# A change to a kernel

A Trainium2 kernel in Tile. Each change is traced through the code before it is run; then its result is given, and at the end why.

## The inputs

From the reference program:

~~~python
D_MODEL = 1024
BATCH = 1
SEQ = 512
DEPTH = 2
DEC_BATCH = 1
DEC_SEQ = 256
PAST_LEN = 128
GRID_W = 64
D_FF = 2816
N_MOD = 9
LRU_W = 384
LRU_BLOCKS = 6
LRU_BS = LRU_W // LRU_BLOCKS
LRU_C = 8.0
CONV_W = 4
RWKV_HEADS = 4
RWKV_HD = 64
RWKV_W = RWKV_HEADS * RWKV_HD
W_LORA = 64
A_LORA = 64
G_LORA = 128
RWKV_IN = 3 * RWKV_W + W_LORA + A_LORA + G_LORA
ATT_HEADS = 6
ATT_KV = 2
ATT_G = ATT_HEADS // ATT_KV
ATT_HD = 64
ATT_Q = ATT_HEADS * ATT_HD
ATT_KVW = ATT_KV * ATT_HD
Q_BLOCK = 128
ROPE_THETA = 10000.0
ROPE_PAIRS = ATT_HD // 4
D_MIX = LRU_W + RWKV_W + ATT_Q
D_IN = 2 * LRU_W + RWKV_IN + ATT_Q + 2 * ATT_KVW
NORM_EPS = 1e-6
GN_EPS = 64e-5
kernel_name = "hybrid_bidir_hymba_encoder"
~~~

The reference program's inputs, by name, type and shape:

~~~text
x_prompt: float32 [1, 512, 1024]
x_sample: float32 [1, 256, 1024]
c_prompt: float32 [1, 1024]
c_sample: float32 [1, 1024]
w_ada: float32 [2, 1024, 9216]
b_ada: float32 [2, 9216]
norm_g: float32 [2, 3, 1024]
ffn_w_in: float32 [2, 2, 1024, 5632]
ffn_w_out: float32 [2, 2, 2816, 1024]
w_mix_in: float32 [2, 1024, 2432]
w_mix_out: float32 [2, 1024, 1024]
lru_conv_w: float32 [2, 4, 384]
lru_conv_b: float32 [2, 384]
lru_w_gate_a: float32 [2, 2, 6, 64, 64]
lru_b_gate_a: float32 [2, 2, 384]
lru_w_gate_x: float32 [2, 2, 6, 64, 64]
lru_b_gate_x: float32 [2, 2, 384]
lru_lambda: float32 [2, 2, 384]
rwkv_mu: float32 [2, 1024]
rwkv_w_up: float32 [2, 2, 64, 256]
rwkv_w0: float32 [2, 2, 256]
rwkv_a_up: float32 [2, 64, 256]
rwkv_a0: float32 [2, 2, 256]
rwkv_g_up: float32 [2, 128, 256]
rwkv_k_k: float32 [2, 256]
rwkv_k_a: float32 [2, 256]
rwkv_r_k: float32 [2, 4, 64]
rwkv_ln_g: float32 [2, 256]
rwkv_ln_b: float32 [2, 256]
attn_q_norm: float32 [2, 64]
attn_k_norm: float32 [2, 64]
~~~

## The kernel

This version passes the check below. Parts that the changes do not touch are left out, as marked.

~~~python
from contextlib import ExitStack
import concourse.bass as bass
import concourse.tile as tile
from concourse import mybir
from concourse._compat import with_exitstack
F32 = mybir.dt.float32
F32R = mybir.dt.float32r
I32 = mybir.dt.int32
AF = mybir.ActivationFunctionType
ALU = mybir.AluOpType
AX = mybir.AxisListType
DM = 1024
KD = 8
SP, SS = 512, 256
T = SP + SS
SEQS = ((0, SP), (SP, SS))
DEPTH = 2
NF = 22
GROUPS = ((0, 6), (6, 6), (12, 5), (17, 5))
NORM_EPS = 1e-6
GN_EPS = 64e-5
EV = (1, 2)
DEC = 0.6065306597126334
SHUF = [i ^ 16 for i in range(32)]
P_BADA, P_NG, P_CW, P_CB, P_BA, P_BX, P_LAM = 0, 72, 96, 108, 111, 117, 123
P_MU, P_W0, P_A0, P_KK, P_KA, P_RK, P_LG, P_LB, P_QN, P_KN = 129, 137, 141, 145, 147, 149, 151, 153, 155, 156
NPRM = 157
C_ID, C_BLK, C_ONE, C_SMF, C_SMB, C_M1F, C_M1B, C_LVF, C_LVB, C_B2 = 0, 128, 256, 384, 512, 640, 672, 704, 832, 960
NCST = 962
NSLOT = (19, 19)
MAGIC = float(0x5F3759DF)
SLACK = 0.6
LOOK = 1
NW = (4, 2)
class Thread:
    def __init__(self, gen, dense, prio):
        self.gen, self.dense, self.prio = gen, dense, prio
        self.ready, self.cond, self.done = 0.0, None, False
class Sched:
    def __init__(self, ratio):
        self.t, self.threads, self.ratio, self.debt = 0.0, [], ratio, 0.0
    def spawn(self, gen, dense=False, prio=0):
        th = Thread(gen, dense, prio)
        th.ready = self.t
        self.threads.append(th)
        return th
    def step(self, th):
        try:
            r = next(th.gen)
        except StopIteration:
            th.done = True
            self.threads.remove(th)
            return
        th.cond = None
        if callable(r):
            th.cond = r
        else:
            th.ready = self.t + r
    def run(self):
        while self.threads:
            act = [th for th in self.threads if th.cond is None or th.cond()]
            assert act, "stuck"
            now = [th for th in act if th.ready <= self.t + 1e-9]
            if not now:
                self.t = min(th.ready for th in act)
                continue
            dn = sorted((th for th in now if th.dense), key=lambda h: (h.prio() if callable(h.prio) else h.prio, h.ready))
            sn = sorted((th for th in now if not th.dense), key=lambda h: (h.prio() if callable(h.prio) else h.prio, h.ready))
            t0 = self.t
            if sn and (self.debt <= SLACK or not dn):
                self.step(sn[0])
                self.debt += (self.t - t0) * self.ratio
            else:
                self.step(dn[0])
                self.debt = max(0.0, self.debt - (self.t - t0))
class Seq:
    def __init__(self, i):
        self.i = i
        self.o, self.n = SEQS[i]
        self.nch = self.n // 64
        self.nt = self.n // 128
@with_exitstack
def trunk_kernel(ctx, tc, xT, cT, wada, wfi, wfo, wmi, wmo, prm, gatew, loraw, cst, rope, scanm, outT, dbg=None):
    nc = tc.nc
    V, A, G, PE = nc.vector, nc.scalar, nc.gpsimd, nc.tensor
    sch = Sched(1.0)
    const = ctx.enter_context(tc.tile_pool(name="const", bufs=1))
    wsp = ctx.enter_context(tc.tile_pool(name="wsp", bufs=NW[0]))
    wraw = ctx.enter_context(tc.tile_pool(name="wraw", bufs=NW[1]))
    adap = ctx.enter_context(tc.tile_pool(name="ada", bufs=2))
    sl = [ctx.enter_context(tc.tile_pool(name=f"slots{i}", bufs=NSLOT[i])) for i in range(2)]
    sm = ctx.enter_context(tc.tile_pool(name="small", bufs=5))
    tiny = ctx.enter_context(tc.tile_pool(name="tiny", bufs=8))
    psd = ctx.enter_context(tc.tile_pool(name="psd", bufs=4, space=bass.MemoryType.PSUM))
    pss = ctx.enter_context(tc.tile_pool(name="pss", bufs=4, space=bass.MemoryType.PSUM))
    dram = ctx.enter_context(tc.tile_pool(name="dram", bufs=1, space=bass.MemoryType.DRAM))
    def slot(q, name, w=None, dt=F32):
        return sl[q.i].tile([128, 2, w or q.n], dt, name=name, tag="s")
    def dbank(n=512, name="db"):
        return psd.tile([128, n], F32, name=name, tag="d")
    def sbank(n=512, name="sb"):
        return pss.tile([128, n], F32, name=name, tag="m")
    def small(w, name="m"):
        t = sm.tile([128, SP + 4], F32, name=name, tag="m")
        return t[:, 0:w]
    def tn(w, name="t"):
        return tiny.tile([128, w], F32, name=name, tag="t")
    def dump(name, q, ap):
        if dbg is not None and name in dbg:
            nc.sync.dma_start(out=dbg[name][:, q.o:q.o + q.n], in_=ap)
    def mm(out, lhsT, rhs, start=True, stop=True):
        PE.matmul(out, lhsT, rhs, start=start, stop=stop, skip_group_check=True)
        k, m, n = lhsT.shape[0], lhsT.shape[-1], rhs.shape[-1]
        if rhs.dtype == F32R:
            sch.t += (n / 2.4 if n >= 256 else 213) * 1e-3
        else:
            conc = 1.0
            if m <= 32:
                conc = 4.0
            elif m <= 64:
                conc = 2.0
            sch.t += max(4 * max(n, m) / 2.4 / conc, 33.0) * 1e-3
    def trp(out, src, idn):
        PE.transpose(out, src, idn)
        sch.t += 0.11
    cs = const.tile([128, NCST], F32, name="cs")
# ... lines 127 to 134 left out
    eye32 = const.tile([128, 32], F32, name="eye32")
    for q in range(4):
        G.tensor_copy(eye32[32 * q:32 * q + 32, :], ident[32 * q:32 * q + 32, 32 * q:32 * q + 32])
    cc = const.tile([128, KD, 2], F32, name="cc")
    nc.sync.dma_start(out=cc, in_=cT)
    sc = const.tile([128, KD, 32], F32, name="sc")
    G.memset(sc, 0.0)
    th_c = const.tile([128, KD, 2], F32, name="th_c")
    A.activation(out=th_c, in_=cc, func=AF.Tanh, scale=0.5)
    V.scalar_tensor_tensor(out=th_c, in0=th_c, scalar=1.0, in1=cc, op0=ALU.add, op1=ALU.mult)
    V.tensor_scalar(sc[:, :, 0:2], th_c, 0.5, None, ALU.mult)
    pr = [const.tile([128, NPRM], F32, name=f"pr{l}") for l in range(DEPTH)]
    nc.sync.dma_start(out=pr[0], in_=prm[0])
    def new_x(q):
        q.xd = [slot(q, f"x{k}") for k in range(4)]
        q.x = [q.xd[k // 2][:, k % 2, :] for k in range(KD)]
    PS, SS_ = Seq(0), Seq(1)
    for q in (PS, SS_):
        new_x(q)
        q.osp = [dram.tile([3, 128, 2, q.n], F32, name=f"osp{q.i}{l}") for l in range(DEPTH)]
        q.xsp = [dram.tile([4, 128, 2, q.n], F32, name=f"xsp{q.i}{l}") for l in range(DEPTH)]
# ... lines 156 to 158 left out
    rp = const.tile([128, 2, SP], F32, name="rp")
    smk = const.tile([128, SP], F32, name="smk")
    gw = const.tile([128, 12, 64], F32, name="gw")
    lw = const.tile([128, 768], F32, name="lw")
    modT = [const.tile([128, 9, KD, 2], F32, name=f"mod{l}") for l in range(DEPTH)]
    scl = [const.tile([128, 3, KD, 2], F32, name=f"scl{l}") for l in range(DEPTH)]
    gat = [const.tile([128, 3, KD, 2], F32, name=f"gat{l}") for l in range(DEPTH)]
    mods_done = set()
    def ada(l, m, lat):
        ps = sbank(256, name="adaps")
        for k in range(KD):
            for jj in range(2):
                u = adap.tile([128, 512], F32, name="adaw", tag="adaw")
                nc.sync.dma_start(out=u, in_=wada[l * 9 + m, k][:, jj * 512:jj * 512 + 512])
                for j in range(2):
                    r = 64 * jj + 32 * j
                    mm(ps[r:r + 32, :], sc[:, k, :], u[:, j * 256:j * 256 + 256], start=(k == 0), stop=(k == KD - 1))
                yield lat
        t = small(256, name="adat")
        V.transpose(out=t, in_=ps)
        V.tensor_tensor(out=modT[l][:, m], in0=t.rearrange("p (a s) -> p a s", s=32)[:, :, 0:2],
                        in1=pr[l][:, P_BADA + m * 8:P_BADA + m * 8 + 8].unsqueeze(2).to_broadcast([128, KD, 2]), op=ALU.add)
        i, w = divmod(m, 3)
        if w == 1:
            V.scalar_tensor_tensor(out=scl[l][:, i], in0=modT[l][:, m], scalar=1.0,
                                   in1=pr[l][:, P_NG + i * 8:P_NG + i * 8 + 8].unsqueeze(2).to_broadcast([128, KD, 2]),
                                   op0=ALU.add, op1=ALU.mult)
        if w == 2:
            V.tensor_scalar(gat[l][:, i], modT[l][:, m], 1.0 if i == 1 else 0.25, None, ALU.mult)
        mods_done.add((l, m))
    def ada_rest():
        for l in range(DEPTH):
            for m in (1, 0, 2, 4, 3, 5, 7, 6, 8):
                if (l, m) not in mods_done:
                    yield from ada(l, m, 2.0)
    def wload(src, n):
        raw = wraw.tile([128, 1024], F32, name="wr", tag="wr")[:, :n]
        nc.sync.dma_start(out=raw, in_=src)
        hi = wsp.tile([128, 1024], F32R, name="wh", tag="wh")
        lo = wsp.tile([128, 1024], F32R, name="wl", tag="wl")
        A.activation(out=hi[:, :n], in_=raw, func=AF.Copy)
        V.tensor_tensor(out=lo[:, :n], in0=raw, in1=hi[:, :n].bitcast(F32), op=ALU.subtract)
        return hi, lo
    def weight_list():
        for l in range(DEPTH):
            for fi in range(2):
                if fi == 1:
                    for mt in range(19):
                        yield wmi[l, mt], 1024
                    for m in range(8):
                        yield wmo[l, m], 1024
                prev = None
                for f0, nf in GROUPS:
                    for p in range(f0, f0 + nf):
                        yield wfi[l, fi, 2 * p], 1024
                        yield wfi[l, fi, 2 * p + 1], 1024
                        if prev is not None:
                            for m in range(8):
                                yield wfo[l, fi, m, :, prev[0] * 128:(prev[0] + prev[1]) * 128], prev[1] * 128
                            prev = None
                    prev = (f0, nf)
                for m in range(8):
                    yield wfo[l, fi, m, :, prev[0] * 128:(prev[0] + prev[1]) * 128], prev[1] * 128
    def wget(q):
        while len(q.wq) < LOOK + 1:
            nx = next(q.wl, None)
            if nx is None:
                break
            q.wq.append(wload(*nx))
        return q.wq.pop(0)
    def mm3(out, w, xs, every):
        wh, wl = w
        nk = len(xs)
        for q, (xh, xl) in enumerate(xs):
            for i, (a, b) in enumerate(((wh, xh), (wh, xl), (wl, xh))):
                mm(out, a[:, q * 128:q * 128 + 128], b, start=(q == 0 and i == 0), stop=(q == nk - 1 and i == 2))
            if q % every == every - 1:
                yield 0.0
    def split(hi, lo, src):
        A.activation(out=hi, in_=src, func=AF.Copy)
        V.tensor_tensor(out=lo, in0=src, in1=hi.bitcast(F32), op=ALU.subtract)
    def rsqrt(out, v, n):
        sh = tiny.tile([128, n], I32, name="sh", tag="t")
        V.tensor_scalar(sh, v.bitcast(I32), 1, None, ALU.logical_shift_right)
        y = tn(n, name="y0")
        V.tensor_scalar(y.bitcast(I32), sh, -1.0, MAGIC, ALU.mult, ALU.add)
        t = tn(n, name="nt")
        for k in range(3):
            V.tensor_tensor(out=t, in0=y, in1=y, op=ALU.mult)
            V.scalar_tensor_tensor(out=t, in0=t, scalar=-0.5, in1=v, op0=ALU.mult, op1=ALU.mult)
            V.scalar_tensor_tensor(out=out if k == 2 else y, in0=t, scalar=1.5, in1=y, op0=ALU.add, op1=ALU.mult)
    def bc_rsqrt(ps, n, mul, add, clamp=None):
        nb = n // 32
        tT = small(n, name="tT")
        V.transpose(out=tT, in_=ps)
# ... lines 254 to 262 left out
        V.transpose(out=rB.rearrange("p (b i) -> p b i", i=32), in_=y.unsqueeze(2).to_broadcast([128, nb, 32]))
        return rB
    def pair(q, name):
        t = slot(q, name, dt=F32R)
        return t[:, 0, :], t[:, 1, :]
    class Norm:
        def __init__(self, q, l, i):
            self.q, self.l, self.i = q, l, i
            self.acc = None
        def add(self, m):
            q = self.q
            if m == 0:
                self.acc = slot(q, "acc")[:, 0, :]
                A.activation(out=self.acc, in_=q.x[0], func=AF.Square)
                return
            s = small(q.n, name="sq")
            A.activation(out=s, in_=q.x[m], func=AF.Square)
            (V if m == 7 else G).tensor_tensor(out=self.acc, in0=self.acc, in1=s, op=ALU.add)
        def finish(self):
            q, l, i = self.q, self.l, self.i
            ps = sbank(q.n, name="ssp")
            mm(ps, ones, self.acc)
            rB = bc_rsqrt(ps, q.n, 1.0 / DM, NORM_EPS)
            self.x = []
            for k in range(KD):
                xh, xl = pair(q, "xn")
                t = small(q.n, name="nx")
                V.tensor_tensor(out=t, in0=q.x[k], in1=rB, op=ALU.mult)
                V.tensor_scalar(t, t, scl[l][:, i, k, q.i:q.i + 1], modT[l][:, 3 * i, k, q.i:q.i + 1], ALU.mult, ALU.add)
                split(xh, xl, t)
                self.x.append((xh, xl))
            return self.x
    def out_proj(q, l, i, xs, nrm, every):
        for m in range(8):
            w = wget(q)
            ps = dbank(q.n, name="ops")
            yield from mm3(ps, w, xs, every)
            V.scalar_tensor_tensor(out=q.x[m], in0=ps, scalar=gat[l][:, i, m, q.i:q.i + 1], in1=q.x[m], op0=ALU.mult, op1=ALU.add)
            if nrm is not None:
                nrm.add(m)
    def ffn(q, l, i, xs, nrm):
        ev = EV[q.i]
        pend = None
        for gi, (f0, nf) in enumerate(GROUPS):
            at = []
            for p in range(f0, f0 + nf):
                wg = wget(q)
                if q.i == 0:
                    pg, pu = dbank(name="pg"), dbank(name="pu")
                else:
                    pb = dbank(name="pb")
                    pg, pu = pb[:, 0:SS], pb[:, SS:2 * SS]
                yield from mm3(pg, wg, xs, ev)
                wu = wget(q)
                yield from mm3(pu, wu, xs, ev)
                s0 = small(q.n, name="sg")
                A.activation(out=s0, in_=pg, func=AF.Tanh, scale=0.5)
                V.scalar_tensor_tensor(out=s0, in0=s0, scalar=1.0, in1=pg, op0=ALU.add, op1=ALU.mult)
                V.tensor_tensor(out=s0, in0=s0, in1=pu, op=ALU.mult)
                ah, al = pair(q, "an")
                split(ah, al, s0)
                at.append((ah, al))
                if pend is not None:
                    yield from pend
                    pend = None
            last = gi == len(GROUPS) - 1
            pend = out_proj(q, l, i, at, nrm if last else None, ev)
        yield from pend
    prm_d = {}
    def prep_params(l):
        p = pr[l]
        d = {}
        d["mu1"] = const.tile([128, 8], F32, name=f"mu1_{l}")
        G.tensor_scalar(d["mu1"], p[:, P_MU:P_MU + 8], -1.0, 1.0, ALU.mult, ALU.add)
        d["muh"] = const.tile([128, 8], F32, name=f"muh_{l}")
        G.tensor_scalar(d["muh"], p[:, P_MU:P_MU + 8], 0.5, None, ALU.mult)
        d["ka1"] = const.tile([128, 2], F32, name=f"ka1_{l}")
        G.tensor_scalar(d["ka1"], p[:, P_KA:P_KA + 2], -0.5, 1.0, ALU.mult, ALU.add)
        d["kah"] = const.tile([128, 2], F32, name=f"kah_{l}")
        G.tensor_scalar(d["kah"], p[:, P_KA:P_KA + 2], 0.5, None, ALU.mult)
        d["bh"] = const.tile([128, 12], F32, name=f"bh_{l}")
        G.tensor_scalar(d["bh"], p[:, P_BA:P_BA + 12], 0.5, None, ALU.mult)
        d["wah"] = const.tile([128, 8], F32, name=f"wah_{l}")
# ... lines 346 to 348 left out
        A.activation(out=ab, in_=lam, func=AF.Abs)
        e = tn(6, name="e")
        A.activation(out=e, in_=ab, func=AF.Exp, scale=-1.0)
        e2 = tn(6, name="e2")
        V.tensor_scalar(e2, e, 2.0, None, ALU.add)
        V.reciprocal(out=e2, in_=e2)
        s = tn(6, name="s_")
        V.tensor_tensor(out=s, in0=e, in1=e2, op=ALU.mult)
        s2 = tn(6, name="s2")
        V.tensor_tensor(out=s2, in0=s, in1=s, op=ALU.mult)
# ... lines 359 to 362 left out
        V.scalar_tensor_tensor(out=u, in0=u, scalar=1.0, in1=s, op0=ALU.add, op1=ALU.mult)
        r = tn(6, name="r_")
        V.tensor_scalar(r, lam, -1.0, 0.0, ALU.mult, ALU.max)
        d["sp8"] = const.tile([128, 6], F32, name=f"sp8_{l}")
        V.scalar_tensor_tensor(out=d["sp8"], in0=u, scalar=2.0, in1=r, op0=ALU.mult, op1=ALU.add)
        V.tensor_scalar(d["sp8"], d["sp8"], 4.0, None, ALU.mult)
        d["sn8"] = const.tile([128, 6], F32, name=f"sn8_{l}")
        V.tensor_scalar(d["sn8"], d["sp8"], -1.0, None, ALU.mult)
        prm_d[l] = d
    def rope_apply(q, src, name):
        n = q.n
        rot = slot(q, "rot")
        V.stream_shuffle(out=rot.rearrange("p a n -> p (a n)"), in_=src.rearrange("p a n -> p (a n)"), mask=SHUF)
        dst = slot(q, name)
        G.tensor_tensor(out=dst, in0=src, in1=rp[:, 0, 0:n].unsqueeze(1).to_broadcast([128, 2, n]), op=ALU.mult)
        V.tensor_tensor(out=rot, in0=rot, in1=rp[:, 1, 0:n].unsqueeze(1).to_broadcast([128, 2, n]), op=ALU.mult)
        V.tensor_tensor(out=dst, in0=dst, in1=rot, op=ALU.add)
        return dst
    def mix_in(q, l, xs, M):
        p, d_, n = pr[l], prm_d[l], q.n
        M.sq, M.qs, M.xc, M.gy, M.f = [], [], [], [], []
        for mt in range(19):
            w = wget(q)
            ps = dbank(n, name="mip")
            yield from mm3(ps, w, xs, EV[q.i])
            if mt < 4:
                if mt % 2 == 0:
                    s, g = slot(q, "sqz"), slot(q, "qg")
                e = mt % 2
                A.activation(out=s[:, e, :], in_=ps, func=AF.Square)
                c = P_QN if mt < 3 else P_KN
                V.tensor_scalar(g[:, e, :], ps, p[:, c:c + 1], None, ALU.mult)
                M.sq.append(s[:, e, :])
                if e == 1:
                    r = rope_apply(q, g, "qr")
                    M.qs += [r[:, 0, :], r[:, 1, :]]
            elif mt == 4:
                M.vf = small(n, name="vf")
                A.activation(out=M.vf, in_=ps, func=AF.Copy)
                M.stage = 1
            elif mt < 8:
                c = mt - 5
                zp = small(n + 3, name="zp")
                G.memset(zp[:, 0:2], 0.0)
                G.memset(zp[:, n + 2:n + 3], 0.0)
                A.activation(out=zp[:, 2:2 + n], in_=ps, func=AF.Copy)
                if c % 2 == 0:
                    xd = slot(q, "xc")
                xc = xd[:, c % 2, :]
                cw = P_CW + c * 4
                V.tensor_scalar(xc, zp[:, 0:n], p[:, cw:cw + 1], p[:, P_CB + c:P_CB + c + 1], ALU.mult, ALU.add)
                for j in range(1, 4):
                    V.scalar_tensor_tensor(out=xc, in0=zp[:, j:j + n], scalar=p[:, cw + j:cw + j + 1], in1=xc,
                                           op0=ALU.mult, op1=ALU.add)
                M.xc.append(xc)
            elif mt < 11:
                c = mt - 8
                if c == 0:
                    gd = [xd, slot(q, "gy")]
                gy = gd[0][:, 1, :] if c == 0 else gd[1][:, c - 1, :]
                yv, y2 = small(n, name="yv"), small(n, name="y2")
                A.activation(out=yv, in_=ps, func=AF.Copy)
                A.activation(out=y2, in_=ps, func=AF.Square)
                V.scalar_tensor_tensor(out=y2, in0=y2, scalar=1.0 / 0.044715, in1=yv, op0=ALU.add, op1=ALU.mult)
                A.activation(out=y2, in_=y2, func=AF.Tanh, scale=0.7978845608028654 * 0.044715)
                V.scalar_tensor_tensor(out=gy, in0=y2, scalar=1.0, in1=yv, op0=ALU.add, op1=ALU.mult)
                M.gy.append(gy)
                M.stage = 2 if mt == 10 else 1
            else:
                i = mt - 11
                zp = small(n + 2, name="zr")
                G.memset(zp[:, 0:1], 0.0)
                G.memset(zp[:, n + 1:n + 2], 0.0)
                if i % 2 == 0:
                    fd = slot(q, "f")
                ft = fd[:, i % 2, :]
                A.activation(out=zp[:, 1:1 + n], in_=ps, func=AF.Copy)
# ... lines 440 to 445 left out
                if i == 7:
                    A.activation(out=ft, in_=ft, func=AF.Tanh, scale=0.5)
                    V.tensor_scalar(ft, ft, 0.5, 0.5, ALU.mult, ALU.add)
                M.f.append(ft)
        M.stage = 3
    def attention(q, l, M):
        n, nt = q.n, q.nt
        yield lambda: M.stage >= 1
        yield 4.0
        rps = sbank(3 * nt * 2, name="rqps")
        for j in range(3):
            for t in range(nt):
                mm(rps[:, (j * nt + t) * 2:(j * nt + t) * 2 + 2], M.sq[j][:, t * 128:t * 128 + 128], blk2)
        rv = tn(6 * nt, name="rv")
        V.tensor_scalar(rv, rps, 1.0 / 64, NORM_EPS, ALU.mult, ALU.add)
        rq = sm.tile([128, 24], F32, name="rq", tag="rq", bufs=2)
        rqv = rq[:, 0:6 * nt]
        rsqrt(rqv, rv, 6 * nt)
        V.tensor_scalar(rqv, rqv, 0.125, None, ALU.mult)
        kr = M.qs[3]
        kp = sbank(n, name="kss")
        mm(kp, blk, M.sq[3])
        rB = bc_rsqrt(kp, n, 1.0 / 64, NORM_EPS)
        V.tensor_tensor(out=kr, in0=kr, in1=rB, op=ALU.mult)
        vp = sbank(n, name="vtp")
        for t in range(nt):
            trp(vp[:, t * 128:t * 128 + 128], M.vf[:, t * 128:t * 128 + 128], ident)
        M.od = [slot(q, "oa"), slot(q, "oa")]
        M.oa = [M.od[0][:, 0, :], M.od[0][:, 1, :], M.od[1][:, 0, :]]
        vt = M.od[1][:, 1, :]
        A.activation(out=vt, in_=vp, func=AF.Copy)
        M.sq = M.vf = None
        yield 4.0
        units = [(j, qt, hh) for j in range(3) for qt in range(nt) for hh in range(2)]
        st = {}
        def stA(u):
            j, qt, hh = units[u]
            b0, c0 = 64 * hh, qt * 128
            S = sbank(n, name="S")
            mm(S, M.qs[j][b0:b0 + 64, c0:c0 + 128], kr[b0:b0 + 64, :])
            mx = tn(1, name="mx")
            V.tensor_reduce(out=mx, in_=S, axis=AX.X, op=ALU.max)
# ... lines 488 to 491 left out
            ssum = tn(1, name="ssum")
            A.activation(out=Pm, in_=S, func=AF.Exp, bias=nb, scale=rq[:, c:c + 1], accum_out=ssum)
            ri = tn(1, name="ri")
            V.reciprocal(out=ri, in_=ssum)
            V.tensor_scalar(Pm, Pm, ri, None, ALU.mult)
            st[u] = Pm
        def stB(u):
            Pm = st[u]
            ptp = sbank(n, name="ptp")
            for kt in range(nt):
                trp(ptp[:, kt * 128:kt * 128 + 128], Pm[:, kt * 128:kt * 128 + 128], ident)
            PT = small(n, name="PT")
            A.activation(out=PT, in_=ptp, func=AF.Copy)
            st[u] = PT
        def stC(u):
            j, qt, hh = units[u]
            b0, c0 = 64 * hh, qt * 128
            if hh == 0:
                st["o"] = sbank(128, name="avp")
            o = st["o"]
            PT = st.pop(u)
            for kt in range(nt):
                mm(o[b0:b0 + 64, :], vt[:, kt * 128 + b0:kt * 128 + b0 + 64], PT[:, kt * 128:kt * 128 + 128],
                   start=(kt == 0), stop=(kt == nt - 1))
            if hh == 1:
                A.activation(out=M.oa[j][:, c0:c0 + 128], in_=o, func=AF.Copy)
# ... lines 518 to 526 left out
    def lru(q, l, M):
        p, d_, n = pr[l], prm_d[l], q.n
        yield lambda: M.stage >= 2
        yield 3.0
        M.ol = []
        for c in range(3):
            xc = M.xc[c]
            th_r, th_i = slot(q, "gr"), slot(q, "gi")
            for d in range(2):
                for t, g in enumerate((th_r, th_i)):
                    ps = sbank(n, name="gps")
                    for b in (0, 64):
                        mm(ps[b:b + 64, :], gw[b:b + 64, (d * 2 + t) * 3 + c, :], xc[b:b + 64, :])
                    bc = t * 6 + d * 3 + c
                    A.activation(out=g[:, d, :], in_=ps, func=AF.Tanh, bias=d_["bh"][:, bc:bc + 1], scale=0.5)
                yield 0.0
            a = slot(q, "a")
            V.scalar_tensor_tensor(out=th_i, in0=th_i, scalar=1.0, in1=xc.unsqueeze(1).to_broadcast([128, 2, n]),
                                   op0=ALU.add, op1=ALU.mult)
            for d in range(2):
                kn, kp = (d_[z][:, d * 3 + c:d * 3 + c + 1] for z in ("sn8", "sp8"))
                A.activation(out=a[:, d, :], in_=th_r[:, d, :], func=AF.Exp, bias=kn, scale=kn)
                A.activation(out=th_r[:, d, :], in_=th_r[:, d, :], func=AF.Tanh, bias=kp, scale=kp)
            for d in range(2):
                a2 = small(n, name="a2")
                G.tensor_tensor(out=a2, in0=a[:, d, :], in1=a[:, d, :], op=ALU.mult)
                V.scalar_tensor_tensor(out=th_r[:, d, :], in0=a2, scalar=1.0, in1=th_r[:, d, :], op0=ALU.add, op1=ALU.mult)
            A.activation(out=th_r, in_=th_r, func=AF.Sqrt, scale=0.25)
            V.tensor_tensor(out=th_i, in0=th_r, in1=th_i, op=ALU.mult)
            V.tensor_tensor_scan(out=th_r[:, 0, :], data0=a[:, 0, :], data1=th_i[:, 0, :], initial=0.0, op0=ALU.mult, op1=ALU.add)
            V.tensor_tensor_scan(out=th_r[:, 1, ::-1], data0=a[:, 1, ::-1], data1=th_i[:, 1, ::-1], initial=0.0,
                                 op0=ALU.mult, op1=ALU.add)
            if c % 2 == 0:
                od = slot(q, "ol")
                M.old = getattr(M, "old", []) + [od]
            o = od[:, c % 2, :]
            G.tensor_tensor(out=o, in0=th_r[:, 0, :], in1=th_r[:, 1, :], op=ALU.add)
            V.scalar_tensor_tensor(out=o, in0=o, scalar=0.5, in1=M.gy[c], op0=ALU.mult, op1=ALU.mult)
            M.ol.append(o)
            yield 5.0
    def c3(ap):
        return ap.rearrange("p (c t) -> p c t", t=64)
    def ch(t, c):
        return t[:, c * 64:c * 64 + 64]
    def tr64(out, src, b):
        mm(out, src, ident[b:b + 64, b:b + 64])
    def rwkv_pair(q, l, hp, M):
        p, n, nch = pr[l], q.n, q.nch
# ... lines 575 to 577 left out
        NC2 = 2 * nch
        kb = slot(q, "kb")
        kk, bon = kb[:, 0, :], kb[:, 1, :]
        V.tensor_scalar(kk, k, p[:, P_KK + hp:P_KK + hp + 1], None, ALU.mult)
        ksq = small(n, name="ksq")
        A.activation(out=ksq, in_=kk, func=AF.Square)
        V.scalar_tensor_tensor(out=bon, in0=r, scalar=p[:, P_RK + hp:P_RK + hp + 1], in1=k, op0=ALU.mult, op1=ALU.mult)
        cs_, at_ = slot(q, "csum"), slot(q, "aa")
        for d in range(2):
            q4 = d * 2 + hp
            up = sbank(n, name="up")
            mm(up, lw[0:64, d * 256 + hp * 128:d * 256 + hp * 128 + 128], wa[0:64, :])
            A.activation(out=cs_[:, d, :], in_=up, func=AF.Tanh, bias=d_["wah"][:, q4:q4 + 1], scale=0.5)
        ap = sbank(n, name="ap")
# ... lines 592 to 597 left out
        V.tensor_tensor_scan(out=cu[:, 0, :], data0=smk[:, 0:n], data1=cs_[:, 0, :], initial=0.0, op0=ALU.mult, op1=ALU.add)
        V.tensor_tensor_scan(out=cu[:, 1, ::-1], data0=smk[:, 0:n], data1=cs_[:, 1, ::-1], initial=0.0, op0=ALU.mult, op1=ALU.add)
        Pt = sl[q.i].tile([128, 2, nch, 65], F32, name="Pt", tag="s")
        G.memset(Pt[:, 0, :, 0:1], 1.0)
        G.memset(Pt[:, 1, :, 64:65], 1.0)
        A.activation(out=Pt[:, 0, :, 1:65], in_=c3(cu[:, 0, :]), func=AF.Exp, scale=-0.5 * DEC)
        A.activation(out=Pt[:, 1, :, 0:64], in_=c3(cu[:, 1, :]), func=AF.Exp, scale=-0.5 * DEC)
        A.activation(out=cu, in_=cu, func=AF.Exp, scale=0.5 * DEC)
        yield 2.0
        kp = sbank(n, name="kkp")
        mm(kp, blk, ksq)
        rB = bc_rsqrt(kp, n, None, None, clamp=1e-24)
        V.tensor_tensor(out=kk, in0=kk, in1=rB, op=ALU.mult)
        bp = sbank(n, name="bp")
        mm(bp, blk, bon)
        V.tensor_tensor(out=bon, in0=v, in1=bp, op=ALU.mult)
        PC = sm.tile([128, 2, nch], F32, name="PC", tag="PC", bufs=2)
        G.tensor_copy(PC[:, 0, :], Pt[:, 0, :, 64])
        G.tensor_copy(PC[:, 1, :], Pt[:, 1, :, 0])
        At, Rt, Bt, Kt = (slot(q, z) for z in ("At", "Rt", "Bt", "Kt"))
        for d in range(2):
            i1, pv = ((1, 0), (0, 1))[d]
            V.scalar_tensor_tensor(out=c3(At[:, d, :]), in0=c3(kk), scalar=-1.0, in1=Pt[:, d, :, pv:pv + 64], op0=ALU.mult, op1=ALU.mult)
            G.tensor_tensor(out=c3(Rt[:, d, :]), in0=c3(r), in1=Pt[:, d, :, i1:i1 + 64], op=ALU.mult)
        V.scalar_tensor_tensor(out=Bt, in0=at_, scalar=1.0, in1=kk.unsqueeze(1).to_broadcast([128, 2, n]), op0=ALU.add, op1=ALU.mult)
        V.scalar_tensor_tensor(out=Bt, in0=Bt, scalar=0.5, in1=cu, op0=ALU.mult, op1=ALU.mult)
        V.tensor_scalar(at_, at_, d_["kah"][:, hp:hp + 1], d_["ka1"][:, hp:hp + 1], ALU.mult, ALU.add)
        G.tensor_tensor(out=at_, in0=at_, in1=k.unsqueeze(1).to_broadcast([128, 2, n]), op=ALU.mult)
        V.tensor_tensor(out=Kt, in0=at_, in1=cu, op=ALU.mult)
        yield 10.0 if q.i == 0 else 7.0
        def fl(t):
            return t.rearrange("p a n -> p (a n)")
        Af, Rf, Bf, Kf = fl(At), fl(Rt), fl(Bt), fl(Kt)
        nbk = 1 if 2 * n <= 512 else 2
        gpb = NC2 // nbk
        wb = gpb * 64
        def dsplit(t, e):
            return fl(t)[:, e * wb:e * wb + wb]
        SC = [[None, None], [None, None]]
        for h in range(2):
            b, nb = 64 * h, 64 - 64 * h
            for i, t in enumerate((Af, Rf)):
                z = slot(q, "SC")
                for e in range(nbk):
                    ps = sbank(wb, name="scps")
                    for c in range(gpb):
                        g = e * gpb + c
                        mm(ch(ps, c)[b:b + 64], ch(Bf, g)[b:b + 64], ch(t, g)[b:b + 64])
                        mm(ch(ps, c)[nb:nb + 64], ch(Kf, g)[b:b + 64], ch(t, g)[b:b + 64])
                    for d in range(2) if nbk == 1 else (e,):
                        o = d * n - e * wb
                        V.tensor_tensor(out=c3(z[:, d, :]), in0=c3(ps[:, o:o + n]),
# ... lines 650 to 652 left out
        BT, SAV = [], []
# ... lines 654 to 665 left out
        ps = sbank(n, name="vtps")
# ... lines 667 to 676 left out
        def blks():
            for h in range(2):
                for b in range(2):
                    z = 64 * h + 32 * b
                    yield h, b, slice(z, z + 32), slice(32 * b, 32 * b + 32)
        def mtile(name):
            return sm.tile([128, NC2, 32], F32, name=name, tag=f"xi{q.i}", bufs=4)
        def t32(ps):
            return ps.rearrange("p (c t) -> p c t", t=32)
        def flat(x):
            return x.rearrange("p c t -> p (c t)")
        XT, X, Y = mtile("XT"), mtile("X"), mtile("Y")
# ... lines 689 to 693 left out
        V.transpose(out=flat(X), in_=flat(XT))
# ... lines 695 to 715 left out
        ps = sbank(NC2 * 32, name="yps")
# ... lines 717 to 732 left out
        ps = sbank(NC2 * 32, name="dps")
# ... lines 734 to 748 left out
        for i in range(nch):
            gs = (i, NC2 - 1 - i)
            sel = slice(i, NC2 - i, NC2 - 1 - 2 * i)
            if i > 0:
# ... lines 753 to 756 left out
                zt = sm.tile([128, 2, 64], F32, name="zt", tag="zt", bufs=3)
# ... lines 758 to 773 left out
            if i > 0:
                spt = sm.tile([128, 2, 64], F32, name="spt", tag="spt", bufs=3)
# ... lines 776 to 805 left out
        V.tensor_reduce(out=st, in_=c3(yp), axis=AX.X, op=ALU.add)
        V.tensor_scalar(st, st, 1.0 / 64, None, ALU.mult)
        V.tensor_tensor(out=y3, in0=c3(yp), in1=st.unsqueeze(2).to_broadcast([128, nch, 64]), op=ALU.subtract)
        ys = small(n, name="ys")
        A.activation(out=ys, in_=yt, func=AF.Square)
        va = tn(nch, name="va")
        V.tensor_reduce(out=va, in_=c3(ys), axis=AX.X, op=ALU.add)
# ... lines 813 to 815 left out
        V.tensor_tensor(out=y3, in0=y3, in1=rs.unsqueeze(2).to_broadcast([128, nch, 64]), op=ALU.mult)
# ... lines 817 to 822 left out
        A.activation(out=yf, in_=yp, func=AF.Identity, bias=p[:, P_LB + hp:P_LB + hp + 1], scale=p[:, P_LG + hp:P_LG + hp + 1])
# ... lines 824 to 826 left out
        V.tensor_tensor(out=yf, in0=yf, in1=gp, op=ALU.mult)
# ... lines 828 to 831 left out
    def chainp(*gs):
        for g in gs:
            yield from g
    def layer_thread(q, th):
        P0 = q.i == 0
        def prio(v):
            th[q.i].prio = v
# ... lines 839 to 843 left out
        for m in range(KD):
            nrm.add(m)
        xs = nrm.finish()
        yield 0.0
        for l in range(DEPTH):
            n2 = Norm(q, l, 1)
            prio(1 if P0 else 2)
            yield from ffn(q, l, 0, xs, n2)
            if P0:
                pst[0] = l
            if l not in prm_d:
                prep_params(l)
                nc.sync.dma_start(out=gw, in_=gatew[l])
                nc.sync.dma_start(out=lw, in_=loraw[l])
                if l == 0:
                    nc.sync.dma_start(out=rp, in_=rope)
                    nc.sync.dma_start(out=smk, in_=scanm)
            yield lambda: (l, 3) in mods_done and (l, 4) in mods_done
            prio(0)
            yield 1.5
            xs = n2.finish()
            for k in range(4):
                nc.sync.dma_start(out=q.xsp[l][k], in_=q.xd[k])
            q.x = q.xd = None
            yield 6.0
            M = Mix()
            M.stage, M.orw = 0, []
            tl = [sch.spawn(attention(q, l, M)), sch.spawn(lru(q, l, M))]
            yield from mix_in(q, l, xs, M)
            xs = None
            n2.x = None
            yield lambda: all(t.done for t in tl)
            dump(f"att{l}", q, M.oa[0])
            dump(f"lru{l}", q, M.ol[0])
            nc.sync.dma_start(out=q.osp[l][0], in_=M.old[0])
            nc.sync.dma_start(out=q.osp[l][1][:, 0, :], in_=M.old[1][:, 0, :])
            nc.sync.dma_start(out=q.osp[l][1][:, 1, :], in_=M.oa[0])
            nc.sync.dma_start(out=q.osp[l][2][:, 0, :], in_=M.oa[1])
            nc.sync.dma_start(out=q.osp[l][2][:, 1, :], in_=M.oa[2])
            M.ol = M.oa = M.od = M.old = None
            def pairs():
                for hp in range(2):
                    yield from rwkv_pair(q, l, hp, M)
            tr = [sch.spawn(pairs())]
            yield lambda: all(t.done for t in tr)
            dump(f"rwkv{l}", q, M.orw[0])
            yield lambda: (l, 5) in mods_done
            yield 3.0
            new_x(q)
            for k in range(4):
                nc.sync.dma_start(out=q.xd[k], in_=q.xsp[l][k])
            xo = []
            od = []
            for k in range(3):
                od.append(slot(q, "ol"))
                nc.sync.dma_start(out=od[k], in_=q.osp[l][k])
            for t in [od[k // 2][:, k % 2, :] for k in range(6)] + M.orw:
                xh, xl = pair(q, "xo")
                split(xh, xl, t)
                xo.append((xh, xl))
            M = None
            n3 = Norm(q, l, 2)
            yield from out_proj(q, l, 1, xo, n3, EV[q.i])
            yield lambda: (l, 6) in mods_done and (l, 7) in mods_done
            yield 1.5
            xs = n3.finish()
            for k in range(KD):
                dump(f"xm{l}{k}", q, q.x[k])
            yield 6.0
            n1 = Norm(q, l + 1, 0) if l + 1 < DEPTH else None
            prio(3 if P0 else (lambda l=l: 2 if pst[0] > l else 4))
            yield lambda: (l, 8) in mods_done
            yield from ffn(q, l, 2, xs, n1)
            if n1 is not None:
                yield lambda: (l + 1, 0) in mods_done and (l + 1, 1) in mods_done
                prio(1 if P0 else 2)
                yield 1.5
                xs = n1.finish()
                yield 6.0
        for k in range(KD):
            nc.sync.dma_start(out=outT[k][:, q.o:q.o + q.n], in_=q.x[k])
    with tc.manual_schedule(engines={mybir.EngineType.PE}):
        for g in (ada(0, 1, 0.0), ada(0, 0, 0.0)):
            for _ in g:
                pass
        for q in (PS, SS_):
            q.wl, q.wq = weight_list(), []
        th = {}
        th[0] = sch.spawn(layer_thread(PS, th), dense=True, prio=1)
        th[1] = sch.spawn(layer_thread(SS_, th), dense=True, prio=2)
        sch.spawn(ada_rest(), prio=-1)
        sch.run()
# ... lines 936 to 952 left out
        same = r // (2 * b) == q // (2 * b)
# ... lines 954 to 971 left out
def _layout(i):
    import numpy as np
    f = {k: np.asarray(v) for k, v in i.items()}
    L = DEPTH
# ... lines 976 to 989 left out
    wmo = f["w_mix_out"][:, rows].reshape(L, KD, 128, 8, 128).transpose(0, 3, 2, 1, 4).reshape(L, 8, 128, 1024)
    def cm(a):
        return a.reshape(a.shape[0], -1, 128).transpose(0, 2, 1)
    pr = np.concatenate([
# ... lines 994 to 998 left out
        np.tile(f["attn_q_norm"], (1, 2))[:, :, None], np.tile(f["attn_k_norm"], (1, 2))[:, :, None],
# ... lines 1000 to 1014 left out
_ORDER = ["xT", "cT", "wada", "wfi", "wfo", "wmi", "wmo", "prm", "gatew", "loraw", "cst", "rope", "scanm"]
def kernel(**inputs):
# ... lines 1017 to 1024 left out
    for name in _ORDER:
        a = lay[name]
        arrays[f"in_{name}_dram"] = a
        args.append(nc.dram_tensor(f"in_{name}_dram", a.shape, _mybir.dt.from_np(a.dtype), kind="ExternalInput").ap())
    args.append(nc.dram_tensor("out_0_dram", (KD, 128, T), F32, kind="ExternalOutput").ap())
# ... lines 1030 to 1035 left out
~~~

## The check

Each version is built for the chip and then run in the instruction-level simulator with its race detector on. The run must end, and the outputs must be finite and agree with the reference within bounds. A version can fail by a data race, a semaphore race, a deadlock, NaN or inf, wrong values, a read of memory that it has not written, or a refusal by the build. The simulator fills memory that was never written with NaN and refuses most reads of bytes that still belong to an earlier tile. Tile gives a tile its slot at its first write; tiles of one tag take their slots in the order in which the code first writes them, while other ready work may be reordered; a deadlock over slots is found when the kernel is built. The race detector takes semaphore waits and drains, with what follows from them, as order. Queue order serves between TensorE's matmuls and transposes, except in the row-tile case below; on another engine it does not order a compute instruction's write after an earlier compute instruction's read, whatever the distance. It also counts as data races, when nothing orders them, two engines on one PSUM bank and 32-partition quadrant, reads included; two matmuls from different row tiles of one tiling mode into one bank and quadrant; and two Pool instructions in which different Q7 cores both read or both write the same 16 partitions, the cores being counted from each operand's start partition. A wait on an engine's compute instruction covers its earlier compute instructions. Most reads of SBUF or PSUM bytes last written under another tensor's name are refused, padding included.

## Change 1, to the kernel above

~~~diff
--- before.py
+++ after.py
@@ -30,8 +30,11 @@
 NSLOT = (19, 19)
 MAGIC = float(0x5F3759DF)
 SLACK = 0.6
-LOOK = 1
-NW = (4, 2)
+LOOK = 2
+LF = 1.6
+LA = 0.0
+NW = 8
+NR = 4
 class Thread:
     def __init__(self, gen, dense, prio):
         self.gen, self.dense, self.prio = gen, dense, prio
@@ -55,7 +58,7 @@
         if callable(r):
             th.cond = r
         else:
-            th.ready = self.t + r
+            th.ready = self.t + (r * LF + LA if r > 0 else 0.0)
     def run(self):
         while self.threads:
             act = [th for th in self.threads if th.cond is None or th.cond()]
@@ -85,8 +88,7 @@
     V, A, G, PE = nc.vector, nc.scalar, nc.gpsimd, nc.tensor
     sch = Sched(1.0)
     const = ctx.enter_context(tc.tile_pool(name="const", bufs=1))
-    wsp = ctx.enter_context(tc.tile_pool(name="wsp", bufs=NW[0]))
-    wraw = ctx.enter_context(tc.tile_pool(name="wraw", bufs=NW[1]))
+    wsp = ctx.enter_context(tc.tile_pool(name="wsp", bufs=NW))
     adap = ctx.enter_context(tc.tile_pool(name="ada", bufs=2))
     sl = [ctx.enter_context(tc.tile_pool(name=f"slots{i}", bufs=NSLOT[i])) for i in range(2)]
     sm = ctx.enter_context(tc.tile_pool(name="small", bufs=5))
@@ -191,34 +193,40 @@
             for m in (1, 0, 2, 4, 3, 5, 7, 6, 8):
                 if (l, m) not in mods_done:
                     yield from ada(l, m, 2.0)
+    def wtile(dt, name):
+        return wsp.tile([128, 512], dt, name=name, tag=name)
     def wload(src, n):
-        raw = wraw.tile([128, 1024], F32, name="wr", tag="wr")[:, :n]
+        raw = wsp.tile([128, 512], F32, name="wr", tag="wr", bufs=NR)[:, :n]
         nc.sync.dma_start(out=raw, in_=src)
-        hi = wsp.tile([128, 1024], F32R, name="wh", tag="wh")
-        lo = wsp.tile([128, 1024], F32R, name="wl", tag="wl")
+        hi, lo = wtile(F32R, "wh"), wtile(F32R, "wl")
         A.activation(out=hi[:, :n], in_=raw, func=AF.Copy)
         V.tensor_tensor(out=lo[:, :n], in0=raw, in1=hi[:, :n].bitcast(F32), op=ALU.subtract)
         return hi, lo
-    def weight_list():
+    def weight_units():
         for l in range(DEPTH):
             for fi in range(2):
                 if fi == 1:
                     for mt in range(19):
-                        yield wmi[l, mt], 1024
+                        yield wmi[l, mt]
                     for m in range(8):
-                        yield wmo[l, m], 1024
+                        yield wmo[l, m]
                 prev = None
                 for f0, nf in GROUPS:
                     for p in range(f0, f0 + nf):
-                        yield wfi[l, fi, 2 * p], 1024
-                        yield wfi[l, fi, 2 * p + 1], 1024
+                        yield wfi[l, fi, 2 * p]
+                        yield wfi[l, fi, 2 * p + 1]
                         if prev is not None:
                             for m in range(8):
-                                yield wfo[l, fi, m, :, prev[0] * 128:(prev[0] + prev[1]) * 128], prev[1] * 128
+                                yield wfo[l, fi, m, :, prev[0] * 128:(prev[0] + prev[1]) * 128]
                             prev = None
                     prev = (f0, nf)
                 for m in range(8):
-                    yield wfo[l, fi, m, :, prev[0] * 128:(prev[0] + prev[1]) * 128], prev[1] * 128
+                    yield wfo[l, fi, m, :, prev[0] * 128:(prev[0] + prev[1]) * 128]
+    def weight_list():
+        for u in weight_units():
+            n = u.shape[-1]
+            for c in range(0, n, 512):
+                yield u[:, c:min(c + 512, n)], min(512, n - c)
     def wget(q):
         while len(q.wq) < LOOK + 1:
             nx = next(q.wl, None)
@@ -226,13 +234,15 @@
                 break
             q.wq.append(wload(*nx))
         return q.wq.pop(0)
-    def mm3(out, w, xs, every):
-        wh, wl = w
+    def mm3(out, q, xs, every):
         nk = len(xs)
-        for q, (xh, xl) in enumerate(xs):
+        for k, (xh, xl) in enumerate(xs):
+            if k % 4 == 0:
+                wh, wl = wget(q)
+            c = (k % 4) * 128
             for i, (a, b) in enumerate(((wh, xh), (wh, xl), (wl, xh))):
-                mm(out, a[:, q * 128:q * 128 + 128], b, start=(q == 0 and i == 0), stop=(q == nk - 1 and i == 2))
-            if q % every == every - 1:
+                mm(out, a[:, c:c + 128], b, start=(k == 0 and i == 0), stop=(k == nk - 1 and i == 2))
+            if k % every == every - 1:
                 yield 0.0
     def split(hi, lo, src):
         A.activation(out=hi, in_=src, func=AF.Copy)
@@ -294,9 +304,8 @@
             return self.x
     def out_proj(q, l, i, xs, nrm, every):
         for m in range(8):
-            w = wget(q)
             ps = dbank(q.n, name="ops")
-            yield from mm3(ps, w, xs, every)
+            yield from mm3(ps, q, xs, every)
             V.scalar_tensor_tensor(out=q.x[m], in0=ps, scalar=gat[l][:, i, m, q.i:q.i + 1], in1=q.x[m], op0=ALU.mult, op1=ALU.add)
             if nrm is not None:
                 nrm.add(m)
@@ -306,15 +315,13 @@
         for gi, (f0, nf) in enumerate(GROUPS):
             at = []
             for p in range(f0, f0 + nf):
-                wg = wget(q)
                 if q.i == 0:
                     pg, pu = dbank(name="pg"), dbank(name="pu")
                 else:
                     pb = dbank(name="pb")
                     pg, pu = pb[:, 0:SS], pb[:, SS:2 * SS]
-                yield from mm3(pg, wg, xs, ev)
-                wu = wget(q)
-                yield from mm3(pu, wu, xs, ev)
+                yield from mm3(pg, q, xs, ev)
+                yield from mm3(pu, q, xs, ev)
                 s0 = small(q.n, name="sg")
                 A.activation(out=s0, in_=pg, func=AF.Tanh, scale=0.5)
                 V.scalar_tensor_tensor(out=s0, in0=s0, scalar=1.0, in1=pg, op0=ALU.add, op1=ALU.mult)
@@ -382,9 +389,8 @@
         p, d_, n = pr[l], prm_d[l], q.n
         M.sq, M.qs, M.xc, M.gy, M.f = [], [], [], [], []
         for mt in range(19):
-            w = wget(q)
             ps = dbank(n, name="mip")
-            yield from mm3(ps, w, xs, EV[q.i])
+            yield from mm3(ps, q, xs, EV[q.i])
             if mt < 4:
                 if mt % 2 == 0:
                     s, g = slot(q, "sqz"), slot(q, "qg")
~~~

### Trace

1. The diff, hunk by hunk.
- Constants: `LOOK` 1 to 2, new `LF = 1.6`, `LA = 0.0`, `NW = 8`, `NR = 4`.
- `Sched.step`: a positive numeric yield is scaled by 1.6, and a zero yield stays zero.
- Pools: `wraw` is gone, and `wsp` takes `bufs=NW`.
- `wtile`/`wload`: tiles shrink to `[128, 512]`. Tags `wh` and `wl` have 8 slots, `wr` has 4.
- `weight_units`/`weight_list`: each weight row block is cut into pieces of at most 512 columns.
- `mm3`: takes the sequence `q`, fetches a piece at each `k % 4 == 0`, and indexes columns by `(k % 4) * 128`.
- `out_proj`, `ffn`, `mix_in`: the explicit `wget` is removed. PSUM tag `d` is used as before.

2. Do the pieces match what `mm3` consumes? For `wfi[l, fi, 2 * p]`, n is 1024, giving pieces [0:512] and [512:1024]. `xs` has 8 entries. k=0 fetches piece 0 and k=3 reads columns 384:512. k=4 fetches piece 1 and k=7 again reads 384:512, which is old column 7·128 = 896. For a group of 6, n is 768, with pieces of 512 and 256: k=4 reads 0:128 and k=5 reads 128:256. For a group of 5, n is 640, with pieces of 512 and 128: k=4 reads 0:128. For `wmo`, `xo` holds six tiles plus `M.orw`, and the old code read one 1024-wide weight by the same index. The two remaining uses, `wmi` and `wfi`, take `xs` with KD = 8 entries. Every product has ceil(nk/4) fetches and as many pieces.

3. Does the order of units still match the order of consumption? The generator gives two `wfi` units, then the eight `wfo` units of the previous group after the first p of the new group. `ffn` runs `pend` after the first pair of the new group, and `out_proj` fetches inside its own body, after the `pu` product. At p=6 the order is wfi 12, wfi 13, then wfo m=0..7 of group 0. Moving `wget` inside `mm3` keeps it, since `yield from` finishes one product before the next starts. Each sequence has its own `q.wl` and `q.wq`.

4. Does the name change in `mm3` capture something wrong? The loop variable was `q` and is now `k`; `wget(q)` receives the sequence. `wh, wl` are assigned at k=0 before their first use. A generator keeps them across `yield 0.0`. `start` holds only at k=0, i=0, and `stop` only at the last k and i=2, so one accumulation group still covers all pieces. For SS, `pg` and `pu` share a bank: the `pu` start clears written bits after `pg` has completed, and `pg` is not added to again. That matches the PSUM page of the Trainium skill: the clear drops bits, not data.

5. Bytes and shapes in `wload`. The DMA writes `raw[:, :n]` from `u[:, c:min(c + 512, n)]`, widths 512, 256 or 128. ScalarE writes `hi[:, :n]`, VectorE writes `lo[:, :n]`. The matmuls read only columns below n (step 2). No padding or stale byte is read. The operands are F32R in SBUF with 128 output partitions, as before.

6. Space per partition. Before: 4·2·4096 = 32768, plus 2·4096 = 8192, total 40960 bytes. After: 8·2·2048 = 32768, plus 4·2048 = 8192, total 40960. There is no growth, and `bufs=` on a tile is already used for `rq`.

7. Can the weight slots deadlock? At the first `wget` the queue is filled to 3 and one is popped. At each later call, the previous piece has had its last matmul issued, one piece is loaded, and one is popped. Live pieces per sequence are at most 3: one in use and two waiting. Both sequences together hold 6 of 8, even when SS sits idle with its three while P0 goes through hundreds. The old count was 2 + 2 = 4 of 4, so a paused sequence already held slots while the other recycled the rest. `raw` is released by ScalarE and VectorE after `hi` and `lo` are written, without a later matmul, so four slots suffice.

8. Does issuing `dbank` before `wget` alter PSUM? A slot is given at the first write, which is the first matmul, after the weight exists in both versions. P0 holds `pg` and `pu`, SS holds `pb`, so at most 3 of 4 banks wait on later matmuls.

9. The scheduler change: waits in `attention`, `lru`, `rwkv_pair` and `layer_thread` grow, so the fixed PE order changes. Data conditions (`M.stage`, `mods_done`, `t.done`) are still lambdas and are not scaled, so no tile that they guard is read before it is emitted. `next` results of 0.0 still give `ready = t`. "stuck" could only come from conditions, and none depends on time.

10. Can the new order overfill tag `s`, 19 slots per sequence? During `mix_in`, xn takes 8, qr 2, oa 2 (sqz before that), xc with gy 3: 15. The f tiles add up to 4, at mt 11, 13, 15, 17. `lru` adds gr, gi, a and then ol. With one f tile: 16, plus gr and gi is 18, plus a is 19; ol then takes a slot that `th_i` or `a` frees with no PE work. With two f tiles and attention unfinished, `a` would have to wait.

11. Does such a wait close a cycle? `a` waits for a qr or xn release. Attention matmuls need tags `m` and `t`, not `s`. The mix products still in PE order after mt 13 and 14 are mt 15 to 18, which is four, and four `d` banks exist if SS holds none; after mt 18 all eight xn slots free. With SS holding a bank the margin is thinner. So a cycle needs a late `lru`, a late attention and SS midway through a product.

12. Timing of that. `stage` 2 comes at mt 10. One P0 mix product is 24·0.213 = 5.1 µs, so the second f tile is asked for at mt 13, at least 15 µs later, and more with sparse work shared in. The `lru` start moves from 3.0 to 4.8 µs, and its gates for c=0 need about 3.4 µs of PE time, so c=0 still falls before mt 13. c=1 is now about 8 µs after c=0 instead of 5, near mt 13 or 14. Attention starts about six products earlier, with 24 units of roughly 1.7 µs; it should be nearly over by then. Its yield lines are left out, so the exact place cannot be fixed.

13. Tag `m` in `small` has 5 slots over both sequences. Long holders are `vf`, the attention `Pm`/`PT` and, over a `yield 2.0`, `ksq` in `rwkv_pair`. `vf` is held 6.4 µs rather than 4. P0 does its mix at priority 0 while SS still has about 169 µs of FFN, so the two attentions are not likely to overlap in layer 0. The unit loop of `attention` is left out, so the count there stays open.

14. Races: all new accesses are ordinary tile accesses, which get their waits from the framework. No row tile, Pool instruction or manual semaphore is added. F32R pieces only change which tile a matmul reads.

15. Weighing. The weight path is exact in indices, order, bytes and slots; its riskiest new access is the short tail piece at k=4 and 5, closed by `c = (k % 4) * 128` against n = 256 or 128. The only open risk is a slot cycle from the stretched yields, possible but not shown. The forecast is a pass, with deadlock as the alternative.

Verdict before the run: it passes the check (chance of passing: 77 in 100).

### Result

The version deadlocked.

~~~text
DeadlockException: Deadlock detected!
Tile gi_5129 (needed by I-5137, InstActivation from kernel.py::547) is waiting for a slot of tag 's' of pool 'slots0' (bufs=19); all of that tag's slots are held by f_4869, f_5075, gr_5128, gy_4598, oa_4416, oa_4417, ol_5017, qr_4137, qr_4235, xc_4335, xc_4509, xn_3832, xn_3838, xn_3844, xn_3850, xn_3856, xn_3862, xn_3868, xn_3874.
Tile wh_5400 (needed by I-5402, InstActivation from kernel.py::202) is waiting for a slot of tag 'wh' (without tag= or offset=, a tile's tag is its name) of pool 'wsp' (bufs=8); all of that tag's slots are held by wh_3980, wh_3998, wh_4028, wh_5140, wh_5195, wh_5229, wh_5303, wh_5349.
Tile adaw_5407 (needed by I-5408, InstDMACopy from kernel.py::174) is waiting for a slot of tag 'adaw' (without tag= or offset=, a tile's tag is its name) of pool 'ada' (bufs=2); all of that tag's slots are held by adaw_5266, adaw_5343.
Tile wr_5626 (needed by I-5627, InstDMACopy from kernel.py::200) is waiting for a slot of tag 'wr' (without tag= or offset=, a tile's tag is its name) of pool 'wsp' (bufs=4); all of that tag's slots are held by wr_5398, wr_5434, wr_5499, wr_5545.
Tile ptp_5253 (needed by I-5254, InstMatmult from kernel.py::126) is waiting for a slot of tag 'm' of pool 'pss' (bufs=4); all of that tag's slots are held by adaps_4861, avp_5248, gps_5134, gps_5213.
If the tiles on a line above must be live at the same time, raise bufs= for their tag or give some of them another tag.
  line 1036, in kernel: with _tile.TileContext(nc) as tc:
~~~

## Trying a fix

All 19 `s` slots of `slots0` are held: eight `xn`, two `qr`, two `oa`, two `xc`, one `gy`, two `f`, `ol_5017` and `gr_5128`. The second gate round of `lru` cannot place `gi_5129`. Its banks `gps_5134` and `gps_5213`, by numbering both gates into `gi`, keep two `m` banks; `adaps_4861` and `avp_5248` hold the others, so `ptp_5253` waits. `xn` or `qr` needs products later in PE order, which closes the cycle step 11 missed. `LF` stretched `yield 5.0` to 8, likely moving this round past `f_5075`. `wh`, `adaw` and `wr` waits follow. The repair must bound slots regardless of timing: 15 plus four `f` is already 19. Starting `lru` after mixing covers every round and both sequences; another 4160-byte slot would not reserve three working tiles.

~~~diff
--- before.py
+++ after.py
@@ -533,5 +533,5 @@
     def lru(q, l, M):
         p, d_, n = pr[l], prm_d[l], q.n
-        yield lambda: M.stage >= 2
+        yield lambda: M.stage >= 3
         yield 3.0
         M.ol = []
~~~

Mixing peaks at 15 plus four `f`, exactly 19, without `lru`. After mt 18 the eight `xn` go: 11 remain, and `gr`, `gi`, `a` and two `ol` make 16; even overlapping rounds reach 19. Gate banks then drain without waiting for attention. Stage 3 does not depend on `lru`, so the condition cannot stick, and no space is added. The changed PE order may expose another wait over `small` or PSUM, especially in left-out attention lines, but a pass is favoured. Chance of passing: 70 in 100.

The patched version passed the check.

The pass confirms that the slot cycle is gone with `LF = 1.6` kept; it was not run on a chip. It does not show which changed line set the cycle off. The patch cures the fault by count. It gives up the overlap of `lru` with its own sequence's products for mt 11 to 18, the first gate round included. `M.stage = 2` no longer starts anything in the printed lines. Attention's left-out lines stay unread.

## Why change 1 failed

The rule that decides the case comes from the message and the code: under a fixed PE order, a tile that waits for a slot must get it without matmuls issued after those that already wait on it. The old kernel had the same tiles of tag `s` and the same 19 slots for them. What protected it was likely the emission order under unscaled yields.

On a chip. The build stops while the instructions are being ordered, so no program exists and nothing reaches a chip.

The trace in hindsight. Step 10 went wrong first. It let ol take "a slot that `th_i` or `a` frees" and then dropped it, but `od` is made at `if c % 2 == 0` and lives through c=1. With one f the c=1 peak is 16+1+3 = 20, and with two f even gr and gi make 20.

Step 11 then set attention apart with "Attention matmuls need tags `m` and `t`, not `s`". It never asked what frees an `m` bank: `ps = sbank(n, name="gps")` is emptied by a Tanh into gr or gi, which are `s` tiles. The "four `d` banks" margin was beside the point, since PE stops at `ptp` first. The step's last sentence is therefore false: the cycle does not need SS midway through a product, and the message shows no wait for a `d` bank.

Step 12 placed c=1 rightly near mt 13, then assumed attention "should be nearly over"; the message shows both qr tiles held and a `ptp` pending. The patched version needs no such estimate, because `lru` starts only after the last mix product.

To carry over. When a change can move work within a manual PE order, as stretched delays do, recount the slot peak at every loop trip with tiles carried over from earlier trips, and follow each waiting write back to the PSUM bank it should empty.
